# A change to a kernel

A Trainium2 kernel in raw Bass. Each change is traced through the code before it is run; then its result is given, and at the end why.

## The inputs

From the reference program:

~~~python
D_MODEL = 1024
BATCH = 1
SEQ = 256
DEPTH = 2
GRID_W = 64
CTX_LEN = 256
HEAD_DIM = 64
A_HEADS = (D_MODEL // HEAD_DIM) // 2
A_KV_HEADS = 2
A_WIDTH = A_HEADS * HEAD_DIM
B_HEADS = (D_MODEL // HEAD_DIM) // 2
B_WIDTH = B_HEADS * HEAD_DIM
DECAY_LORA = 64
ICLR_LORA = 64
GATE_LORA = 128
C_HEADS = D_MODEL // HEAD_DIM
C_KV_HEADS = 4
C_WIDTH = C_HEADS * HEAD_DIM
WINDOW = 128
Q_BLOCK = 128
D_FF = 2816
N_MOD = 9
ROPE_THETA = 10000.0
EPS = 1e-6
GN_EPS = 64e-5
NEG_BIG = -1e30
A_COLS = A_WIDTH + 2 * A_KV_HEADS * HEAD_DIM
A_SPLITS = (A_WIDTH, A_WIDTH + A_KV_HEADS * HEAD_DIM)
RWKV_COLS = 3 * B_WIDTH + 2 * DECAY_LORA + 2 * ICLR_LORA + GATE_LORA
RWKV_SPLITS = (B_WIDTH, 2 * B_WIDTH, 3 * B_WIDTH, 3 * B_WIDTH + 2 * DECAY_LORA,
               3 * B_WIDTH + 2 * DECAY_LORA + 2 * ICLR_LORA)
EVEN_COLS = A_COLS + RWKV_COLS
ODD_COLS = C_WIDTH + 2 * C_KV_HEADS * HEAD_DIM
ODD_SPLITS = (C_WIDTH, C_WIDTH + C_KV_HEADS * HEAD_DIM)
ATTN_QBLOCK = 128
def setup_inputs(seed=0):
    out = dict(first_inputs(seed))
    for name, value in second_inputs(seed + 1).items():
        if name != "x":
            out[name + "_2"] = value
    return out
def setup_inputs(seed=0):
    import zlib
    import numpy as np
    out = dict(_drawn_inputs(seed))
    spreads = {}
    factors = {'q_gain': 8.0,
     'k_gain': 8.0,
     'rwkv_w2': 4.206,
     'rwkv_k_k': 6.811,
     'rwkv_k_a': 4.948,
     'rwkv_gn_w': 8.0,
     'rwkv_gn_b': 8.0,
     'sink': 8.0,
     'l0_norm_2': 5.519,
     'l0_b_mod_2': 3.897,
     'l0_mla_q_norm_2': 8.0,
     'l0_mla_w_uq_2': 4.408,
     'l0_mla_kv_norm_2': 8.0,
     'l0_mlstm_conv_b_2': 64.0,
     'l0_mlstm_b_i_2': 63.922,
     'l0_mlstm_norm_2': 6.803,
     'l1_norm_2': 3.949,
     'l1_b_mod_2': 4.035,
     'l1_gla_norm_2': 8.0,
     'l1_na_rpb_2': 8.0}
    for name, (base, spread) in spreads.items():
        noise = np.random.default_rng([zlib.crc32(name.encode()), seed]).standard_normal(out[name].shape)
        drawn = base * np.exp(spread * noise) if base else spread * noise
        out[name] = __import__('jax').numpy.asarray(drawn.astype(out[name].dtype))
    for name, factor in factors.items():
        out[name] = (out[name] * factor).astype(out[name].dtype)
    return out
~~~

## The kernel

This version passes the check below. Parts that the changes do not touch are left out, as marked.

~~~python
from contextlib import ExitStack
import numpy as np
# ... lines 3 to 8 stand in the diff
P = 128
D = 1024
KT = D // P
TC = 256
T = 2 * TC
TT = T // P
DFF = 2816
FT = DFF // P
GRID_W = 64
HD = 64
# ... lines 19 to 21 left out
RING = 4
OUT_PARTS = (8, 7, 7)
LEVELS = (1, 2, 4, 8, 16, 32, 64)
# ... lines 25 to 28 left out
VECS = [("c", 16), ("c2", 16), ("bmod0", 72), ("bmod1", 72), ("bm0", 24), ("bm1", 24), ("qgain", 1), ("kgain", 1), ("mu", 30), ("w0", 8), ("a0", 8),
        ("kk", 4), ("ka", 4), ("rk", 4), ("gnw", 4), ("gnb", 4), ("sink", 16), ("fgain", 8),
        ("n0", 8), ("qn", 3), ("kvn", 2), ("cw", 24), ("cb", 8), ("bi", 1), ("bf", 1), ("mn", 4),
# ... lines 32 to 39 stand in the diff
    for name, n in table:
        out[name] = (at, n)
        at += n
    return out, at
MOD_BATCHES = [(0, 28), (28, 72), (72, 116), (116, 160), (160, 192)]
# ... lines 45 to 47 left out
def ffn_slabs(f):
    lo, hi = MOD_BATCHES[f + 1]
    return [(f"ffn_in{f}", 2 * FT + hi - lo), (f"ffn_out{f}", len(OUT_PARTS) * KT)]
SLABS = [("mods", MOD_BATCHES[0][1]), *ffn_slabs(0), ("even_in", 21), ("even_out", KT), *ffn_slabs(1), *ffn_slabs(2),
# ... lines 52 to 57 stand in the diff
GAIN_NORMS = [("fgain", 0, 6), ("fn", 4, 9)]
FFNS = [(ALL, 2 * KT), (ALL, 8 * KT), (ALL, 72 + 2 * KT), (LAT, 72 + 8 * KT)]
LINEARS = [("even_in", 21, 1), ("odd_in", 12, 4), ("l0_in", 30, 6), ("l1_in", 29, 7)]
RESIDUALS = [("even_out", ALL, 5 * KT), ("odd_out", LAT, 72 + 5 * KT), ("l0_out", ALL, 144 + 2 * KT),
             ("l1_out", LAT, 168 + 2 * KT)]
ATTENTIONS = ("even", "odd", "mla", "na")
def linear_copies_before(p, who):
    return 2 + sum((n + 1 - who) // 2 for _, n, _ in LINEARS[:p])
def attention_units(which):
# ... lines 67 to 70 left out
    if which == "mla":
        return [(t, b, qt) for t in range(4) for qt in range(TT) for b in range(2)]
# ... lines 73 to 81 stand in the diff
            return ctx.enter_context(nc.sbuf_tensor(name, shape, F32))
# ... lines 83 to 92 stand in the diff
        smallw = sb("small_weights", [P, NS])
        MODS = sb("modulation", [P, 192, 2])
# ... lines 95 to 100 left out
        pb = [ctx.enter_context(nc.psum_tensor(f"bank{i}", [P, 512], F32)) for i in range(8)]
        def V(name, i=0, n=1):
            return vec[:, VO[name][0] + i:VO[name][0] + i + n]
# ... lines 104 to 109 stand in the diff
        def tiles(ap, n=P):
            return ap.rearrange("p (a n) -> p a n", n=n)
# ... lines 112 to 115 left out
        def segments(cols):
            return [(s, a, b) for s, (a, b) in enumerate((CTX, LAT)) if a >= cols[0] and b <= cols[1]]
# ... lines 118 to 122 left out
        slot_full = [sem(f"slot_full{i}") for i in range(RING)]
# ... lines 124 to 137 stand in the diff
        values_ready = sem("values_by_token_ready")
# ... lines 139 to 147 left out
        def take(pe, n, i=None, per=0):
# ... lines 149 to 154 stand in the diff
            act.wait_ge(loaded, 16 * 4)
# ... lines 156 to 161 stand in the diff
            dve.memset(epsb[:, 0:1], EPS)
# ... lines 163 to 169 left out
        def mods_scalar(act):
            act.activation(conds[:, :, :].rearrange("p c k -> p (c k)"), V("c", 0, 4 * KT), ACT.Silu).then_inc(conds_ready, 1)
        def mod_product(pe, w, kt, cond, column):
            return pe.matmul(pb[7][:, column], w[:, kt * P:(kt + 1) * P], conds[:, cond, 2 * kt:2 * kt + 2],
                             start=kt == 0, stop=kt == KT - 1)
# ... lines 175 to 199 left out
        def square_tiles(act, cols, x_ready, x0):
            a, b = cols
            for kt in range(KT):
                if x_ready is not None:
                    act.wait_ge(x_ready, x0 + kt)
                act.activation(SQ[:, kt, a:b], X[:, kt, a:b], ACT.Square).then_inc(squared, 1)
        def root(act, cols, bank, place):
            a, b = cols
# ... lines 208 to 224 stand in the diff
                pe.wait_ge(squared, place * KT + kt + 1)
                mm = pe.matmul(pb[bank][:, a:b], C("ones"), SQ[:, kt, a:b], start=kt == 0, stop=kt == KT - 1)
# ... lines 227 to 229 left out
        def norm_vector(dve, n):
            (a, b), _, _, bank, place = NORMS[n]
            dve.wait_ge(rooted, place + 1)
# ... lines 233 to 239 stand in the diff
            root(act, LAT, bank, place)
        def gain_norm_tensor(pe, g):
            sum_squares(pe, LAT, *GAIN_NORMS[g][1:])
        def gain_norm_vector(dve, g):
            gain, bank, place = GAIN_NORMS[g]
            a, b = LAT
            dve.wait_ge(rooted, place + 1)
            dve.reciprocal(pb[bank + 1][:, a:b], WORK[:, 0, a:b])
            dve.drain()
            for kt in range(KT):
                dve.scalar_tensor_tensor(out=X[:, kt, a:b], in0=X[:, kt, a:b], scalar=V(gain, kt),
# ... lines 251 to 289 stand in the diff
            with dve.Fori(0, KT // 4) as i:
                for k in range(4):
                    dve.wait_ge(slab_done, i * (4 * slabs_each) + (n0 + slabs_each * (k + 1)))
                    for s, p, q in segments(cols):
                        x = X[:, bass.ds(i * 4 + k, 1), p:q].rearrange("p o t -> p (o t)")
                        g = MODS[:, bass.ds(i * 4 + (gate + k), 1), s:s + 1].rearrange("p o t -> p (o t)")
                        ins = dve.scalar_tensor_tensor(out=x, in0=pb[bank0 + k][:, p:q], scalar=g, in1=x,
                                                       op0=ALU.mult, op1=ALU.add)
                    ins.then_inc(added, 1)
        def residual_tensor(pe, r):
            stage, (a, b), _ = RESIDUALS[r]
            pe.wait_ge(mixer_ready, r + 1)
            with pe.Fori(0, KT // 4) as i:
                for k in range(4):
                    w = take(pe, SLAB_AT[stage][0] + k, i, 4)
                    pe.wait_ge(mixer_added, i * 4 + (r * KT + k + 1))
                    for kt in range(KT):
                        mm = pe.matmul(pb[k][:, a:b], w[:, kt * P:(kt + 1) * P], H[:, kt, a:b], start=kt == 0,
                                       stop=kt == KT - 1)
                    mm.then_inc(slab_done, 1)
# ... lines 310 to 376 stand in the diff
            if which == "even":
# ... lines 378 to 391 left out
        def attend_tensor(pe, a):
            which, u0 = ATTENTIONS[a], units_before(a)
# ... lines 394 to 397 left out
            for it in range(n + 3):
# ... lines 399 to 416 left out
                if 0 <= u < n:
                    _, nk, _, ch = attention_operands(which, *units[u])
# ... lines 419 to 426 left out
        def attend_vector(dve, a):
# ... lines 428 to 434 stand in the diff
                    t, b, qt = units[it]
                    nk = attention_operands(which, t, b, qt)[1]
# ... lines 437 to 443 stand in the diff
                        bias = WORK[:, 0:8, :].rearrange("p a (b k) -> p (a b) k", k=TC)[:, it, :]
                        dve.tensor_tensor(sc[:, TC:T], sc[:, TC:T], bias, ALU.add)
# ... lines 446 to 465 left out
                            dve.scalar_tensor_tensor(out=st[:, 1:2], in0=C("padkeys"), scalar=st[:, 4:5],
                                                     in1=st[:, 1:2], op0=ALU.mult, op1=ALU.add)
# ... lines 468 to 506 left out
        qk_normed, qk_turned = sem("head_normed"), sem("head_rotated_half_ready")
        values_turned = sem("values_transposed")
        q_turned, q_rotated, k_turned = sem("query_half_ready"), sem("queries_rotated"), sem("key_half_ready")
# ... lines 510 to 512 left out
        mq_turned, mq_rotated, mk_turned = sem("mla_query_half_ready"), sem("mla_queries_rotated"), sem("mla_key_half_ready")
# ... lines 514 to 523 stand in the diff
                dve.tensor_tensor(x[:, TC:T], scratch[:, i, 0:TC], scratch[:, i, TC:T], ALU.add)
# ... lines 525 to 529 left out
        def even_heads_scalar(act):
# ... lines 531 to 534 left out
            for i in range(5):
                act.wait_ge(qk_summed, i + 1)
                act.activation(WORK[:, i, :], pb[i][:, :], ACT.Sqrt, bias=epsb[:, 1:2] if i < 4 else epsb[:, 0:1],
                               scale=1.0 if i < 4 else 1.0 / HD).then_inc(qk_rooted, 1)
            act.wait_ge(values_turned, 1)
            act.activation(WORK[:, 12:16, 0:P], tiles(pb[5][:, :]), ACT.Copy).then_inc(values_ready, 1)
        def even_heads_tensor(pe):
# ... lines 542 to 549 left out
            for i in range(5):
                pe.wait_ge(qk_normed, i + 1)
                pe.matmul(pb[i][:, TC:T], C("rot"), BIG[:, i, TC:T], start=True, stop=True).then_inc(qk_turned, 1)
        def even_heads_vector(dve):
            for i in range(5):
                dve.wait_ge(qk_rooted, i + 1)
                dve.reciprocal(pb[i][:, :], WORK[:, i, :])
                dve.drain()
# ... lines 558 to 564 stand in the diff
            all_copied(pe, 1, 1)
            for i in range(8):
                pe.matmul(pb[i][:, TC:T], C("rot"), BIG[:, i, TC:T], start=True, stop=True).then_inc(q_turned, 1)
            pe.wait_ge(q_rotated, 1)
            for i in range(2):
                pe.matmul(pb[i][:, TC:T], C("rot"), BIG[:, 8 + i, TC:T], start=True, stop=True).then_inc(k_turned, 1)
# ... lines 571 to 579 stand in the diff
            for tt in range(TT):
# ... lines 581 to 636 left out
        def mla_heads_vector(dve):
# ... lines 638 to 644 left out
            dve.wait_ge(slab_done, UP0 + 6)
# ... lines 646 to 655 stand in the diff
            pool.dma_start(WORK[:, 0:8, :].rearrange("p a b -> p (a b)"), nabias).then_inc(nab_loaded, 16)
# ... lines 657 to 684 left out
        RR = WORK[:, 0:4, :]
# ... lines 686 to 692 stand in the diff
        shifted, ranks_ready = sem("tokens_shifted"), sem("low_ranks_ready")
        kk_squared, kk_summed, kk_rooted, kk_ready = (sem(f"removal_key_{x}") for x in ("squared", "summed", "rms", "ready"))
# ... lines 695 to 701 left out
        x_ready, x_copied = sem("off_block_product_ready"), sem("off_block_product_copied")
# ... lines 703 to 775 left out
        def wkv_group_tensor(pe, d, j, g):
            AL_, BE_, KA_ = FACTORS[g % 2]
# ... lines 778 to 852 left out
        def wkv_scalar(act):
# ... lines 854 to 858 left out
            def decays(g):
                AL_, _, KA_ = FACTORS[g % 2]
# ... lines 861 to 909 left out
        def wkv_factors(pool, g):
            d, j = g // 4, g % 4
            AL_, BE_, KA_ = FACTORS[g % 2]
# ... lines 913 to 927 left out
            if g == 4:
# ... lines 929 to 934 stand in the diff
                    wkv_group_vector(dve, d, j, 4 * d + j)
# ... lines 936 to 954 left out
                    dve.drain().then_inc(state_ready, 1)
# ... lines 956 to 962 stand in the diff
            strict, incl = C("su" if d == 0 else "sl"), C("iu" if d == 0 else "il")
            one, one_t = (C("ml", 0, P), C("mu", 0, P)) if d == 0 else (C("mu", 0, P), C("ml", 0, P))
# ... lines 965 to 1053 left out
        ACOL = WORK[:, 10, 0:TT * ROWS].rearrange("p (t r) -> p t r", r=ROWS)
# ... lines 1055 to 1115 left out
                    dve.tensor_tensor(tiles(RD), tiles(pb[0][:, :]), over(C("nu" if d == 0 else "nl"), TT), ALU.add)\
# ... lines 1117 to 1275 left out
        def gla_tensor(pe):
# ... lines 1277 to 1283 left out
            def pairs(u):
                g, hb = u // 2, u % 2
                d, j, rows = g // 2, g % 2, slice(HD * hb, HD * hb + HD)
                QC, QL = QC2[g % 2], QL2[g % 2]
# ... lines 1288 to 1360 left out
        def gla_vector(dve):
            dve.memset(ONES_ROW, 1.0)
            def log_spans(g):
                d, j = g // 2, g % 2
                hk, hq = (0, 1) if d == 0 else (1, 0)
                QC, QL = QC2[g % 2], QL2[g % 2]
# ... lines 1367 to 1390 left out
            def factors(g):
                d, j = g // 2, g % 2
                hk, hq = (0, 1) if d == 0 else (1, 0)
                QC, QL = QC2[g % 2], QL2[g % 2]
# ... lines 1395 to 1519 left out
        @block.scalar
# ... lines 1521 to 1565 stand in the diff
            sp.dma_start(vec[:, :], vecs).then_inc(loaded, 16)
            sp.dma_start(X[:, :, :], xin).then_inc(loaded, 16)
            sp.dma_start(cst[:, :], consts).then_inc(loaded, 16)
            sp.dma_start(smallw[:, :], small).then_inc(loaded, 16)
            def load(n, src, i=None, per=0):
                free = n - RING + 1
                if i is not None:
                    sp.wait_ge(slab_done, i * per + free)
# ... lines 1574 to 1578 left out
            for stage, count in SLABS + [("ffn_out", 0)]:
# ... lines 1580 to 1582 left out
                first = RING if n == 0 else 0
# ... lines 1584 to 1605 left out
def shape_constants():
# ... lines 1607 to 1637 left out
    for name, bases in (("me", (64,)), ("mo", (0,)), ("mk", (0, 64))):
        cos, sin = np.ones((P, TC), np.float32), np.zeros((P, TC), np.float32)
# ... lines 1640 to 1646 left out
    start = np.clip(q % GRID_W - 8, 0, GRID_W - 16)
# ... lines 1648 to 1656 stand in the diff
    odd = heads([h for q in range(2) for j in range(4) for h in (8 * q + j, 8 * q + 4 + j)])
    slabs_k, slabs_f = [], []
# ... lines 1659 to 1663 left out
    mods = np.concatenate([tiled(w) for w in (a["w_mod"][0], a["w_mod"][1], a["l0_w_mod_2"], a["l1_w_mod_2"])], 0)
# ... lines 1665 to 1671 stand in the diff
        out = np.zeros((w.shape[0], len(cols)), np.float32)
# ... lines 1673 to 1695 left out
        cols = np.concatenate([q, none(32)] if h % 2 == 0 else [q[64:], none(32), q[:64]])
# ... lines 1697 to 1722 left out
         "fn": col(a["final_norm_2"])}
# ... lines 1724 to 1738 stand in the diff
    laid = lay_out({n: np.asarray(x) for n, x in inputs.items()})
    nc = bacc.Bacc("TRN2", target_bir_lowering=False, num_devices=1)
    arrays, args = {}, []
    for name in INPUTS:
        arrays[name] = np.ascontiguousarray(laid[name])
        args.append(nc.dram_tensor(name, arrays[name].shape, F32, kind="ExternalInput").ap())
# ... lines 1745 to 1748 left out
~~~

## The check

Each version is built for the chip and then run in the instruction-level simulator with its race detector on. The run must end, and the outputs must be finite and agree with the reference within bounds. A version can fail by a data race, a semaphore race, a deadlock, NaN or inf, wrong values, a read of memory that it has not written, or a refusal by the build. The simulator fills memory that was never written with NaN and refuses most reads of bytes that still belong to an earlier tile.

## Change 1, to the kernel above

~~~diff
--- before.py
+++ after.py
@@ -3,6 +3,7 @@
 import concourse.bass as bass
 from concourse import mybir
 F32 = mybir.dt.float32
+F32R = mybir.dt.float32r
 ALU = mybir.AluOpType
 ACT = mybir.ActivationFunctionType
 AX = mybir.AxisListType
@@ -32,8 +33,9 @@
         ("n1", 8), ("bg", 4), ("gln", 4), ("fn", 8)]
 CONSTS = [("ident", P), ("ones", P), ("blk", P), ("rot", P), ("rotm", P), ("ident64", 64), ("sel_i", 64),
           ("sel_f", 64), ("mu", 7 * P), ("ml", 7 * P), ("su", P), ("sl", P), ("iu", P), ("il", P),
-          ("nu", P), ("nl", P), ("cosa", TC), ("sina", TC), ("cosme", TC), ("sinme", TC), ("cosmo", TC),
-          ("sinmo", TC), ("cosmk", TC), ("sinmk", TC), ("wmask", 2 * TC), ("namask", 2 * TC), ("reset", T), ("padkeys", 1)]
+          ("nu", P), ("nl", P), ("cosa", TC), ("sina", TC), ("padkeys", 1)]
+TABLES = [("reset", T), ("wmask", 2 * TC), ("cosme", TC), ("sinme", TC), ("cosmo", TC), ("sinmo", TC), ("cosmk", TC),
+          ("sinmk", TC), ("namask", 2 * TC)]
 SMALL = [("w2", 512), ("a2", 512), ("g2", 512), ("wg", 256)]
 def offsets(table):
     at, out = 0, {}
@@ -52,6 +54,10 @@
          ("odd_in", 12), ("odd_out", KT), *ffn_slabs(3), ("l0_in", 30), ("mla_up", 6), ("l0_out", KT), ("l1_in", 29),
          ("l1_out", KT)]
 SLAB_AT, N_SLABS = offsets(SLABS)
+SPLIT_AT, N_SPLITS = offsets([(stage, 2 * FT if stage.startswith("ffn_in") else n) for stage, n in SLABS
+                              if stage.startswith("ffn") or stage.endswith("_in")])
+VECTOR_SPLIT_AT, _ = offsets([(stage, n if stage.startswith("ffn_out") else n - 2) for stage, (_, n) in SPLIT_AT.items()])
+FIRST_SPLITS = [stage for stage in SPLIT_AT if not stage.startswith("ffn_out")]
 NORMS = [(ALL, 0, KT, 0, 0), (ALL, 3 * KT, 4 * KT, 0, 1), (ALL, 6 * KT, 7 * KT, 4, 2),
          (ALL, 72, 72 + KT, 0, 3), (ALL, 72 + 3 * KT, 72 + 4 * KT, 0, 4), (LAT, 72 + 6 * KT, 72 + 7 * KT, 4, 5),
          (ALL, 144, 144 + KT, 2, 7), (ALL, 168, 168 + KT, 4, 8)]
@@ -73,9 +79,10 @@
     return [(t, b, qt) for t in range(4) for qt in (2, 3) for b in range(2)]
 def units_before(a):
     return sum(len(attention_units(which)) for which in ATTENTIONS[:a])
-def build(nc, xin, ctx2, stream_k, stream_f, vecs, consts, small, nabias, out):
+def build(nc, xin, ctx2, stream_k, stream_f, vecs, consts, tables, small, nabias, out):
     VO, NV = offsets(VECS)
     CO, NCST = offsets(CONSTS)
+    TO, _ = offsets(TABLES)
     SO, NS = offsets(SMALL)
     with ExitStack() as ctx:
         def sb(name, shape):
@@ -83,10 +90,15 @@
         def sem(name):
             return ctx.enter_context(nc.semaphore(name))
         X = sb("residual_stream", [P, KT, T])
+        with ExitStack() as shared:
+            H_HI = shared.enter_context(nc.sbuf_tensor("input_hi", [P, KT, T], F32R))
+            HID = shared.enter_context(nc.sbuf_tensor("hidden_hi_lo", [P, 58, T], F32R))
+            SPLIT = shared.enter_context(nc.sbuf_tensor("weights_hi_lo", [P, 2, 2, D], F32R))
+        H_LO = HID[:, 30 + 20:30 + 28, :]
         H = sb("mixer_io", [P, KT, T])
         BIG = sb("projections", [P, 30, T])
         WORK = sb("work", [P, 28, T])
-        SPARE = sb("spare_tiles", [P, 2, T])
+        SPARE = sb("spare_tiles", [P, 8, T])
         ring = sb("weight_ring", [P, RING, D])
         vec = sb("vectors", [P, NV])
         cst = sb("constants", [P, NCST])
@@ -104,6 +116,11 @@
         def C(name, i=0, n=None):
             o, w = CO[name]
             return cst[:, o + i:o + i + (w if n is None else n)]
+        def TAB(name, i=0, n=None):
+            first = {"cosme": "cosme", "sinme": "cosme", "cosmo": "cosme", "sinmo": "cosme", "cosmk": "cosme",
+                     "sinmk": "cosme"}.get(name, name)
+            o, w = TO[name][0] - TO[first][0] + 3 * T, TO[name][1]
+            return SPARE[:, :, :].rearrange("p a t -> p (a t)")[:, o + i:o + i + (w if n is None else n)]
         def S(name, p0, p1, i, n):
             o = SO[name][0]
             return smallw[p0:p1, o + i:o + i + n]
@@ -124,14 +141,21 @@
         slab_done = sem("slab_multiplied")
         conds_ready = sem("silu_of_condition_ready")
         mods_ready = sem("modulation_ready")
+        hi_ready = sem("weights_hi_ready")
+        split_ready = sem("weights_lo_ready")
+        first_ready = sem("first_weights_lo_ready")
+        tables_loaded = sem("tables_loaded")
         squared = sem("tile_squared")
         summed = sem("squares_summed")
         rooted = sem("rms_ready")
         scaled = sem("tile_scaled")
         modulated = sem("tile_modulated")
+        input_split = sem("tile_split")
         copied = [sem("tile_copied_by_scalar"), sem("tile_copied_by_vector")]
         gated = sem("gate_tile_silu")
         hidden = sem("hidden_tile_ready")
+        hidden_hi = sem("hidden_tile_hi_ready")
+        hidden_split = sem("hidden_tile_lo_ready")
         ffn_added = sem("ffn_tile_added")
         mixer_added = sem("mixer_tile_added")
         heads_ready = sem("heads_ready")
@@ -149,6 +173,28 @@
             full = 16 * (n // RING + 1)
             pe.wait_ge(slot_full[n % RING], full if i is None else i * (16 * per // RING) + full)
             return ring[:, n % RING, :]
+        def split_hi(act, place, n, words=D, i=None, per=0):
+            w = take(act, n, i, per)
+            act.activation(SPLIT[:, place % 2, 0, 0:words], w[:, 0:words], ACT.Copy).then_inc(hi_ready, 1)
+        def split_lo(eng, place, n, count, words=D, ready=split_ready):
+            eng.wait_ge(hi_ready, count)
+            eng.tensor_tensor(SPLIT[:, place % 2, 1, 0:words], ring[:, n % RING, 0:words],
+                              SPLIT[:, place % 2, 0, 0:words].bitcast(F32), ALU.subtract).then_inc(ready, 1)
+        def first_splits_scalar(act, stage):
+            names = list(SPLIT_AT)
+            if stage != names[0]:
+                last = names[names.index(stage) - 1]
+                act.wait_ge(slab_done, sum(SLAB_AT[last]))
+            for k in range(2):
+                split_hi(act, k, SLAB_AT[stage][0] + k)
+        def first_splits_gpsimd(pool, stage):
+            for k in range(2):
+                split_lo(pool, k, SLAB_AT[stage][0] + k, SPLIT_AT[stage][0] + k + 1, D, first_ready)
+        def split_product(pe, out, place, q, x_hi, x_lo, first, last):
+            w = slice(q * P, (q + 1) * P)
+            pe.matmul(out, SPLIT[:, place % 2, 0, w], x_hi, start=first, stop=False)
+            pe.matmul(out, SPLIT[:, place % 2, 0, w], x_lo, start=False, stop=False)
+            return pe.matmul(out, SPLIT[:, place % 2, 1, w], x_hi, start=False, stop=last)
         def setup_scalar(act):
             act.sem_inc(copied[0], 2)
             act.sem_inc(gated, 2)
@@ -156,6 +202,7 @@
             act.wait_ge(prepared, 1)
         def setup_vector(dve):
             dve.sem_inc(copied[1], 2)
+            dve.sem_inc(split_ready, 2)
             dve.sem_inc(hidden, 2)
             dve.sem_inc(ffn_added, 4)
             dve.sem_inc(mixer_added, 4)
@@ -208,17 +255,21 @@
             act.wait_ge(summed, place + 1)
             act.activation(WORK[:, 0, a:b], pb[bank][:, a:b], ACT.Sqrt, bias=epsb[:, 0:1], scale=1.0 / D)\
                .then_inc(rooted, 1)
-        def norm_scalar(act, n, x_ready=None, x0=0):
+        NORMED = WORK[:, 12:20, :]
+        def norm_scalar(act, n, stage, x_ready=None, x0=0):
             cols, shift, scale, bank, place = NORMS[n]
+            a, b = cols
             square_tiles(act, cols, x_ready, x0)
             root(act, cols, bank, place)
+            first_splits_scalar(act, stage)
             act.wait_ge(mods_ready, (1, 2, 2, 3, 3, 4, 4, 5)[n])
             for kt in range(KT):
                 act.wait_ge(scaled, place * KT + kt + 1)
                 for s, p, q in segments(cols):
-                    ins = act.activation(H[:, kt, p:q], H[:, kt, p:q], ACT.Identity,
-                                         bias=MODS[:, shift + kt, s:s + 1], scale=MODS[:, scale + kt, s:s + 1])
-                ins.then_inc(modulated, 1)
+                    act.activation(NORMED[:, kt, p:q], NORMED[:, kt, p:q], ACT.Identity,
+                                   bias=MODS[:, shift + kt, s:s + 1], scale=MODS[:, scale + kt, s:s + 1])
+                act.drain()
+                act.activation(H_HI[:, kt, a:b], NORMED[:, kt, a:b], ACT.Copy).then_inc(modulated, 1)
         def sum_squares(pe, cols, bank, place):
             a, b = cols
             for kt in range(KT):
@@ -233,7 +284,11 @@
             dve.reciprocal(pb[bank + 1][:, a:b], WORK[:, 0, a:b])
             dve.drain()
             for kt in range(KT):
-                dve.tensor_tensor(H[:, kt, a:b], X[:, kt, a:b], pb[bank + 1][:, a:b], ALU.mult).then_inc(scaled, 1)
+                dve.tensor_tensor(NORMED[:, kt, a:b], X[:, kt, a:b], pb[bank + 1][:, a:b], ALU.mult).then_inc(scaled, 1)
+            for kt in range(KT):
+                dve.wait_ge(modulated, n * KT + kt + 1)
+                dve.tensor_tensor(H_LO[:, kt, a:b], NORMED[:, kt, a:b], H_HI[:, kt, a:b].bitcast(F32), ALU.subtract)\
+                   .then_inc(input_split, 1)
         def gain_norm_scalar(act, g, x_ready, x0):
             _, bank, place = GAIN_NORMS[g]
             square_tiles(act, LAT, x_ready, x0)
@@ -251,39 +306,52 @@
                                          in1=pb[bank + 1][:, a:b], op0=ALU.mult, op1=ALU.mult).then_inc(scaled, 1)
         def linear_tensor(pe, p):
             stage, n, norm = LINEARS[p]
-            n0 = SLAB_AT[stage][0]
             def product(m, i=None):
-                w = take(pe, n0 + m, i, RING)
+                c = VECTOR_SPLIT_AT[stage][0] + m + 1
+                pe.wait_ge(split_ready, c if i is None else i * 4 + c)
                 c = linear_copies_before(p, m % 2) - 2 + m // 2 + 1
                 pe.wait_ge(copied[m % 2], c if i is None else i * 2 + c)
                 for kt in range(KT):
                     if m == 0:
-                        pe.wait_ge(modulated, norm * KT + kt + 1)
-                    mm = pe.matmul(pb[m % 4][:, :], w[:, kt * P:(kt + 1) * P], H[:, kt, :], start=kt == 0,
-                                   stop=kt == KT - 1)
+                        pe.wait_ge(input_split, norm * KT + kt + 1)
+                    mm = split_product(pe, pb[m % 4][:, :], m, kt, H_HI[:, kt, :], H_LO[:, kt, :], kt == 0, kt == KT - 1)
                 mm.then_inc(slab_done, 1)
+            pe.wait_ge(first_ready, 2 * FIRST_SPLITS.index(stage) + 2)
             with pe.Fori(0, n // 4) as i:
                 for k in range(4):
                     product(k, i)
             for m in range(n // 4 * 4, n):
                 product(m)
-        def linear_copies(eng, copy, p, who):
+        def linear_steps(eng, p, step):
+            n = LINEARS[p][1]
+            turns = (n - 2) // 4
+            with eng.Fori(0, turns) as i:
+                for k in range(4):
+                    step(k, i)
+            for m in range(4 * turns, n):
+                step(m, None)
+        def linear_out(m, i):
+            return BIG[:, m, :] if i is None else BIG[:, bass.ds(i * 4 + m, 1), :].rearrange("p o t -> p (o t)")
+        def linear_scalar(act, p):
             stage, n, _ = LINEARS[p]
-            def one(m, i=None):
-                d = SLAB_AT[stage][0] + m + 1
-                eng.wait_ge(slab_done, d if i is None else i * 4 + d)
-                dst = BIG[:, m, :] if i is None else BIG[:, bass.ds(i * 4 + m, 1), :].rearrange("p o t -> p (o t)")
-                copy(dst, pb[m % 4][:, :]).then_inc(copied[who], 1)
-            with eng.Fori(0, n // 4) as i:
-                for k in range(who, 4, 2):
-                    one(k, i)
-            for m in range(n // 4 * 4, n):
-                if m % 2 == who:
-                    one(m)
-        def linear_scalar(act, p):
-            linear_copies(act, lambda d, s: act.activation(d, s, ACT.Copy), p, 0)
+            n0 = SLAB_AT[stage][0]
+            def step(m, i):
+                act.wait_ge(slab_done, n0 + m + 1 if i is None else i * 4 + (n0 + m + 1))
+                if i is not None or m + 2 < n:
+                    split_hi(act, m, n0 + m + 2, D, i, 4)
+                if m % 2 == 0:
+                    act.activation(linear_out(m, i), pb[m % 4][:, :], ACT.Copy).then_inc(copied[0], 1)
+            linear_steps(act, p, step)
         def linear_vector(dve, p):
-            linear_copies(dve, dve.tensor_copy, p, 1)
+            stage, n, _ = LINEARS[p]
+            n0, s0 = SLAB_AT[stage][0], SPLIT_AT[stage][0]
+            def step(m, i):
+                if i is not None or m + 2 < n:
+                    split_lo(dve, m, n0 + m + 2, s0 + m + 3 if i is None else i * 4 + (s0 + m + 3))
+                if m % 2:
+                    dve.wait_ge(slab_done, n0 + m + 1 if i is None else i * 4 + (n0 + m + 1))
+                    dve.tensor_copy(linear_out(m, i), pb[m % 4][:, :]).then_inc(copied[1], 1)
+            linear_steps(dve, p, step)
         def all_copied(eng, p, who):
             eng.wait_ge(copied[who], linear_copies_before(p + 1, who))
         def add_tiles(dve, cols, gate, slabs_each, n0, bank0, added):
@@ -310,67 +378,125 @@
         def residual_vector(dve, r):
             stage, cols, gate = RESIDUALS[r]
             add_tiles(dve, cols, gate, 1, SLAB_AT[stage][0], 0, mixer_added)
+        GATE, HIDDEN = WORK[:, 14:16, :], WORK[:, 16:18, :]
+        def slab_in_turn(k, per):
+            return k // 2 * per // 2 + k % 2
+        def mod_in_turn(k):
+            return k // 2 * 4 + 2 + k % 2
         def ffn_turns(f):
-            n, t, out = SLAB_AT[f"ffn_in{f}"][0], f * FT, []
+            n, t, out = SLAB_AT[f"ffn_in{f}"][0], 0, []
             for turns, cond in FFN_RUNS[f]:
                 per = 4 if cond is None else 8
                 out.append((turns, cond, per, n, t))
                 n, t = n + per * turns, t + 2 * turns
             return out
+        def ffn_loop(eng, f, turn):
+            runs = ffn_turns(f)
+            for r, (turns, cond, per, n, t) in enumerate(runs):
+                turns -= r == len(runs) - 1
+                with eng.Fori(0, turns) as i:
+                    turn(i, per, n, t)
+            turn(None, per, n + per * turns, t + 2 * turns)
         def ffn_tensor(pe, f):
             a, b = FFNS[f][0]
-            norm, m0 = (0, 2, 3, 5)[f], 0
+            stage = f"ffn_in{f}"
+            norm, m0, s0 = (0, 2, 3, 5)[f], 0, VECTOR_SPLIT_AT[stage][0]
             pe.wait_ge(mods_ready, f + 1)
-            for turns, cond, per, n0, t0 in ffn_turns(f):
+            pe.wait_ge(first_ready, 2 * FIRST_SPLITS.index(stage) + 2)
+            for turns, cond, per, n0, t in ffn_turns(f):
+                t0 = f * FT + t
                 with pe.Fori(0, turns) as i:
                     for k in range(4):
-                        w = take(pe, n0 + k * per // 4, i, per)
+                        pe.wait_ge(split_ready, i * 4 + (s0 + 2 * t + k + 1))
                         pe.wait_ge(hidden if k % 2 else gated, i * 2 + (t0 + k // 2 + 1))
                         for kt in range(KT):
                             if k == 0:
-                                pe.wait_ge(modulated, norm * KT + kt + 1)
-                            mm = pe.matmul(pb[k][:, a:b], w[:, kt * P:(kt + 1) * P], H[:, kt, a:b], start=kt == 0,
-                                           stop=kt == KT - 1)
+                                pe.wait_ge(input_split, norm * KT + kt + 1)
+                            mm = split_product(pe, pb[k][:, a:b], k, kt, H_HI[:, kt, a:b], H_LO[:, kt, a:b], kt == 0,
+                                               kt == KT - 1)
                         mm.then_inc(slab_done, 1)
-                        if cond is not None:
-                            w = take(pe, n0 + 2 * k + 1, i, per)
-                            for kt in range(KT):
-                                mm = mod_product(pe, w, kt, cond, bass.ds(i * 8 + (m0 + 2 * k), 2))
-                            mm.then_inc(slab_done, 1)
+                        if k % 2 and cond is not None:
+                            for m in (k - 1, k):
+                                w = take(pe, n0 + mod_in_turn(m), i, per)
+                                for kt in range(KT):
+                                    mm = mod_product(pe, w, kt, cond, bass.ds(i * 8 + (m0 + 2 * m), 2))
+                                mm.then_inc(slab_done, 1)
                 m0 += 8 * turns
-            n0 = SLAB_AT[f"ffn_out{f}"][0]
-            pe.wait_ge(hidden, 2 + (f + 1) * FT)
+            s0 = VECTOR_SPLIT_AT[f"ffn_out{f}"][0]
             pe.wait_ge(mods_ready, f + 2)
             with pe.Fori(0, KT // 4) as i:
                 for k in range(4):
                     pe.wait_ge(ffn_added, i * 4 + (f * KT + k + 1))
                     t = 0
                     for part, n in enumerate(OUT_PARTS):
-                        w = take(pe, n0 + len(OUT_PARTS) * k + part, i, 4 * len(OUT_PARTS))
+                        s = len(OUT_PARTS) * k + part
+                        pe.wait_ge(split_ready, i * 4 * len(OUT_PARTS) + (s0 + s + 3))
                         for q in range(n):
-                            mm = pe.matmul(pb[4 + k][:, a:b], w[:, q * P:(q + 1) * P], BIG[:, t, a:b], start=t == 0,
-                                           stop=t == FT - 1)
+                            if k == 0:
+                                pe.wait_ge(hidden_split, f * FT + t + 1)
+                            mm = split_product(pe, pb[4 + k][:, a:b], s, q, HID[:, t, a:b], HID[:, FT + t, a:b], t == 0,
+                                               t == FT - 1)
                             t += 1
                         mm.then_inc(slab_done, 1)
+        def out_slabs(f):
+            n0 = SLAB_AT[f"ffn_out{f}"][0]
+            return [(n0 + s, OUT_PARTS[s % len(OUT_PARTS)] * P) for s in range(len(OUT_PARTS) * KT)]
+        def hidden_tile(t, i, a, b):
+            return HID[:, t, a:b] if i is None else HID[:, bass.ds(i * 2 + t, 1), a:b].rearrange("p o t -> p (o t)")
         def ffn_scalar(act, f):
             a, b = FFNS[f][0]
-            for turns, _, per, n0, t0 in ffn_turns(f):
-                with act.Fori(0, turns) as i:
-                    for j in range(2):
-                        act.wait_ge(slab_done, i * per + (n0 + j * per // 2 + 1))
-                        act.wait_ge(hidden, i * 2 + (t0 + j + 1))
-                        act.activation(WORK[:, j, a:b], pb[2 * j][:, a:b], ACT.Silu).then_inc(gated, 1)
+            slabs = out_slabs(f)
+            def turn(i, per, n, t):
+                at = (lambda c, step: c) if i is None else (lambda c, step: i * step + c)
+                for k in range(4):
+                    act.wait_ge(slab_done, at(n + slab_in_turn(k, per) + 1, per))
+                    if i is None and k >= 2:
+                        split_hi(act, k, *slabs[k - 2])
+                    else:
+                        split_hi(act, k, n + slab_in_turn(k + 2, per), D, i, per)
+                    j = k // 2
+                    if k % 2 == 0:
+                        act.wait_ge(hidden, at(f * FT + t + j + 1, 2))
+                        act.activation(GATE[:, j, a:b], pb[2 * j][:, a:b], ACT.Silu).then_inc(gated, 1)
+                    else:
+                        act.wait_ge(hidden, at(2 + f * FT + t + j + 1, 2))
+                        act.activation(hidden_tile(t + j, i, a, b), HIDDEN[:, j, a:b], ACT.Copy).then_inc(hidden_hi, 1)
+            ffn_loop(act, f, turn)
+            for s in range(2, len(slabs)):
+                act.wait_ge(slab_done, slabs[s - 2][0] + 1)
+                split_hi(act, s, *slabs[s])
         def ffn_vector(dve, f):
             (a, b), gate = FFNS[f]
-            for turns, _, per, n0, t0 in ffn_turns(f):
-                with dve.Fori(0, turns) as i:
-                    for j in range(2):
-                        dve.wait_ge(slab_done, i * per + (n0 + j * per // 2 + per // 4 + 1))
-                        dve.wait_ge(gated, i * 2 + (2 + t0 + j + 1))
-                        h = BIG[:, bass.ds(i * 2 + (t0 - f * FT + j), 1), a:b].rearrange("p o t -> p (o t)")
-                        dve.tensor_tensor(h, WORK[:, j, a:b], pb[2 * j + 1][:, a:b], ALU.mult).then_inc(hidden, 1)
+            slabs, s0, s1 = out_slabs(f), SPLIT_AT[f"ffn_in{f}"][0], SPLIT_AT[f"ffn_out{f}"][0]
+            def turn(i, per, n, t):
+                at = (lambda c, step: c) if i is None else (lambda c, step: i * step + c)
+                for k in range(4):
+                    if i is None and k >= 2:
+                        split_lo(dve, k, slabs[k - 2][0], s1 + k - 1, slabs[k - 2][1])
+                    else:
+                        split_lo(dve, k, n + slab_in_turn(k + 2, per), at(s0 + 2 * t + k + 3, 4))
+                    if k % 2:
+                        j = k // 2
+                        dve.drain()
+                        dve.wait_ge(slab_done, at(n + slab_in_turn(k, per) + 1, per))
+                        dve.wait_ge(gated, at(2 + f * FT + t + j + 1, 2))
+                        dve.tensor_tensor(HIDDEN[:, j, a:b], GATE[:, j, a:b], pb[k][:, a:b], ALU.mult).then_inc(hidden, 1)
+                        dve.wait_ge(hidden_hi, at(f * FT + t + j + 1, 2))
+                        dve.tensor_tensor(hidden_tile(FT + t + j, i, a, b), HIDDEN[:, j, a:b],
+                                          hidden_tile(t + j, i, a, b).bitcast(F32), ALU.subtract).then_inc(hidden_split, 1)
+            ffn_loop(dve, f, turn)
             mods_vector(dve, f + 1, SLAB_AT[f"ffn_out{f}"][0])
-            add_tiles(dve, (a, b), gate, len(OUT_PARTS), SLAB_AT[f"ffn_out{f}"][0], 4, ffn_added)
+            for s in range(2, len(slabs) + 2):
+                if s < len(slabs):
+                    split_lo(dve, s, slabs[s][0], s1 + s + 1, slabs[s][1])
+                if (s - 1) % len(OUT_PARTS) == 0:
+                    kt = (s - 1) // len(OUT_PARTS) - 1
+                    dve.wait_ge(slab_done, slabs[s - 2][0] + 1)
+                    for q, p, r in segments((a, b)):
+                        ins = dve.scalar_tensor_tensor(out=X[:, kt, p:r], in0=pb[4 + kt % 4][:, p:r],
+                                                       scalar=MODS[:, gate + kt, q:q + 1], in1=X[:, kt, p:r],
+                                                       op0=ALU.mult, op1=ALU.add)
+                    ins.then_inc(ffn_added, 1)
         def attention_operands(which, t, b, qt):
             q0, nk = qt * P, (TC if qt < 2 else T)
             rows = slice(HD * b, HD * b + HD)
@@ -428,7 +554,10 @@
             which, u0 = ATTENTIONS[a], units_before(a)
             units = attention_units(which)
             n = len(units)
+            if which == "odd":
+                dve.wait_ge(tables_loaded, 16 * 2)
             if which == "na":
+                dve.wait_ge(tables_loaded, 16 * 4)
                 dve.wait_ge(nab_loaded, 16)
             for it in range(n + 4):
                 if it < n:
@@ -437,7 +566,7 @@
                     sc, st = score_bank[it % 3], stat[:, it % 3, :]
                     dve.wait_ge(scores_ready, u0 + it + 1)
                     if which in ("odd", "na"):
-                        mask = C("wmask" if which == "odd" else "namask", (qt - 2) * TC, TC)
+                        mask = TAB("wmask" if which == "odd" else "namask", (qt - 2) * TC, TC)
                         dve.tensor_tensor(sc[:, TC:T], sc[:, TC:T], mask, ALU.add)
                         dve.drain()
                     if which == "na":
@@ -514,10 +643,10 @@
         def rotate(dve, jobs, scale, scratch, turned):
             for i, (x, bank, cos, sin) in enumerate(jobs):
                 tmp = scratch[:, i, :]
-                dve.scalar_tensor_tensor(out=tmp[:, 0:TC], in0=x[:, TC:T], scalar=scale, in1=C(cos), op0=ALU.mult,
+                dve.scalar_tensor_tensor(out=tmp[:, 0:TC], in0=x[:, TC:T], scalar=scale, in1=cos, op0=ALU.mult,
                                          op1=ALU.mult)
                 dve.wait_ge(turned, i + 1)
-                dve.scalar_tensor_tensor(out=tmp[:, TC:T], in0=bank[:, TC:T], scalar=scale, in1=C(sin), op0=ALU.mult,
+                dve.scalar_tensor_tensor(out=tmp[:, TC:T], in0=bank[:, TC:T], scalar=scale, in1=sin, op0=ALU.mult,
                                          op1=ALU.mult)
             dve.drain()
             for i, (x, _, _, _) in enumerate(jobs):
@@ -558,7 +687,7 @@
                 dve.scalar_tensor_tensor(out=BIG[:, i, :], in0=BIG[:, i, :], scalar=V("qgain" if i < 4 else "kgain"),
                                          in1=pb[i][:, :], op0=ALU.mult, op1=ALU.mult).then_inc(qk_normed, 1)
             dve.drain()
-            rotate(dve, [(BIG[:, i, :], pb[i], "cosa", "sina") for i in range(5)], 1.0, WORK[:, 0:5, :], qk_turned)
+            rotate(dve, [(BIG[:, i, :], pb[i], C("cosa"), C("sina")) for i in range(5)], 1.0, WORK[:, 0:5, :], qk_turned)
             dve.drain().then_inc(heads_ready, 1)
         def odd_heads_tensor(pe):
             all_copied(pe, 1, 0)
@@ -571,9 +700,9 @@
             turn_values(pe, BIG[:, 10:12, :], 2, 2).then_inc(values_turned, 1)
         def odd_heads_vector(dve):
             all_copied(dve, 1, 0)
-            rotate(dve, [(BIG[:, i, :], pb[i], "cosa", "sina") for i in range(8)], HD ** -0.5, WORK[:, 0:8, :], q_turned)
+            rotate(dve, [(BIG[:, i, :], pb[i], C("cosa"), C("sina")) for i in range(8)], HD ** -0.5, WORK[:, 0:8, :], q_turned)
             dve.drain().then_inc(q_rotated, 1)
-            rotate(dve, [(BIG[:, 8 + i, :], pb[i], "cosa", "sina") for i in range(2)], 1.0, WORK[:, 0:2, :], k_turned)
+            rotate(dve, [(BIG[:, 8 + i, :], pb[i], C("cosa"), C("sina")) for i in range(2)], 1.0, WORK[:, 0:2, :], k_turned)
             dve.drain().then_inc(heads_ready, 1)
         def odd_heads_scalar(act):
             act.wait_ge(values_turned, 2)
@@ -646,10 +775,12 @@
             for t in range(4):
                 dve.tensor_copy(WORK[:, 16 + t, :], pb[4 + t][:, :]).then_inc(v_copied, 1)
             dve.wait_ge(q_copied, 8)
-            rotate(dve, [(WORK[:, h, :], pb[h], "cosmo" if h % 2 else "cosme", "sinmo" if h % 2 else "sinme")
+            dve.wait_ge(tables_loaded, 16 * 3)
+            rotate(dve, [(WORK[:, h, :], pb[h], TAB("cosmo" if h % 2 else "cosme"),
+                          TAB("sinmo" if h % 2 else "sinme"))
                          for h in range(8)], 1.0, WORK[:, 20:28, :], mq_turned)
             dve.drain().then_inc(mq_rotated, 1)
-            rotate(dve, [(BIG[:, 29, :], pb[0], "cosmk", "sinmk")], 1.0, WORK[:, 20:21, :], mk_turned)
+            rotate(dve, [(BIG[:, 29, :], pb[0], TAB("cosmk"), TAB("sinmk"))], 1.0, WORK[:, 20:21, :], mk_turned)
             dve.drain().then_inc(heads_ready, 1)
         def na_heads_gpsimd(pool):
             pool.wait_ge(modulated, 8 * KT)
@@ -686,7 +817,7 @@
         VTOK = WORK[:, 4:8, :]
         TOK = WORK[:, 8:11, :]
         SIG, CUM, AA, EX = (WORK[:, 11 + i, :] for i in range(4))
-        FACTORS = [[WORK[:, 15 + i, :] for i in range(3)], [SPARE[:, 0, :], SPARE[:, 1, :], BIG[:, 4, :]]]
+        FACTORS = [[WORK[:, 15 + i, :] for i in range(3)], [SPARE[:, i, :] for i in range(3)]]
         STATE = [tiles(WORK[:, 18 + i, 0:4 * HD], HD) for i in range(2)]
         MT, MB, TI, TTI, XS = ([WORK[:, 18 + 5 * hb + i, :] for hb in range(2)] for i in range(5))
         NGH = [BIG[:, 28 + hb, :] for hb in range(2)]
@@ -929,6 +1060,7 @@
                 pool.wait_ge(state_ready, NCH)
             pool.tensor_tensor(RR[:, j, :], BIG[:, R_ + j, :], EX, ALU.mult).then_inc(factors_ready, 1)
         def wkv_vector(dve):
+            dve.wait_ge(tables_loaded, 16)
             wkv_decay_sums(dve, 0)
             for d in range(2):
                 for j in range(4):
@@ -956,7 +1088,7 @@
         def wkv_decay_sums(dve, g):
             step = 1 if g < 4 else -1
             dve.wait_ge(rates_ready, g + 1)
-            dve.tensor_tensor_scan(CUM[:, ::step], C("reset"), SIG[:, ::step], 0.0, ALU.mult, ALU.add)
+            dve.tensor_tensor_scan(CUM[:, ::step], TAB("reset"), SIG[:, ::step], 0.0, ALU.mult, ALU.add)
             dve.drain()
             dve.tensor_tensor(SIG, CUM, SIG, ALU.subtract).then_inc(decay_summed, 1)
         def wkv_group_vector(dve, d, j, g):
@@ -1521,45 +1653,62 @@
         def _(act):
             setup_scalar(act)
             mods_scalar(act)
-            norm_scalar(act, 0)
+            norm_scalar(act, 0, "ffn_in0")
             ffn_scalar(act, 0)
-            norm_scalar(act, 1, ffn_added, 4 + 1)
+            norm_scalar(act, 1, "even_in", ffn_added, 4 + 1)
             linear_scalar(act, 0)
             even_heads_scalar(act)
             attend_scalar(act, 0)
             wkv_features_scalar(act)
             wkv_scalar(act)
             wkv_readout_scalar(act)
-            norm_scalar(act, 2, mixer_added, 4 + 1)
+            norm_scalar(act, 2, "ffn_in1", mixer_added, 4 + 1)
             ffn_scalar(act, 1)
-            norm_scalar(act, 3, ffn_added, 4 + KT + 1)
+            norm_scalar(act, 3, "ffn_in2", ffn_added, 4 + KT + 1)
             ffn_scalar(act, 2)
-            norm_scalar(act, 4, ffn_added, 4 + 2 * KT + 1)
+            norm_scalar(act, 4, "odd_in", ffn_added, 4 + 2 * KT + 1)
             linear_scalar(act, 1)
             odd_heads_scalar(act)
             attend_scalar(act, 1)
-            norm_scalar(act, 5, mixer_added, 4 + KT + 1)
+            norm_scalar(act, 5, "ffn_in3", mixer_added, 4 + KT + 1)
             ffn_scalar(act, 3)
             gain_norm_scalar(act, 0, ffn_added, 4 + 3 * KT + 1)
             act.wait_ge(ctx2_loaded, 16)
-            norm_scalar(act, 6, scaled, GAIN_NORMS[0][2] * KT + 1)
+            norm_scalar(act, 6, "l0_in", scaled, GAIN_NORMS[0][2] * KT + 1)
             linear_scalar(act, 2)
             mla_heads_scalar(act)
             attend_scalar(act, 2)
             mlstm_scalar(act)
             readout_scalar(act, 0)
-            norm_scalar(act, 7, mixer_added, 4 + 2 * KT + 1)
+            norm_scalar(act, 7, "l1_in", mixer_added, 4 + 2 * KT + 1)
             linear_scalar(act, 3)
             na_heads_scalar(act)
             attend_scalar(act, 3)
             gla_scalar(act)
             readout_scalar(act, 1)
             gain_norm_scalar(act, 1, mixer_added, 4 + 3 * KT + 1)
+        def load_table(pool, first, last, stage):
+            a, b = TO[first][0], sum(TO[last])
+            pool.wait_ge(slab_done, sum(SLAB_AT[stage]))
+            pool.dma_start(SPARE[:, :, :].rearrange("p a t -> p (a t)")[:, 3 * T:3 * T + b - a], tables[:, a:b])\
+                .then_inc(tables_loaded, 16)
         @block.gpsimd
         def _(pool):
+            first_splits_gpsimd(pool, "ffn_in0")
+            first_splits_gpsimd(pool, "even_in")
+            load_table(pool, "reset", "reset", "even_in")
             wkv_gpsimd(pool)
+            first_splits_gpsimd(pool, "ffn_in1")
+            first_splits_gpsimd(pool, "ffn_in2")
+            first_splits_gpsimd(pool, "odd_in")
+            load_table(pool, "wmask", "wmask", "odd_in")
             pool.wait_ge(scaled, 5 * KT)
             pool.dma_start(X[:, :, 0:TC], ctx2).then_inc(ctx2_loaded, 16)
+            first_splits_gpsimd(pool, "ffn_in3")
+            first_splits_gpsimd(pool, "l0_in")
+            load_table(pool, "cosme", "sinmk", "l0_in")
+            first_splits_gpsimd(pool, "l1_in")
+            load_table(pool, "namask", "namask", "l1_in")
             na_heads_gpsimd(pool)
         @block.sync
         def _(sp):
@@ -1648,9 +1797,7 @@
     inside = (k % GRID_W >= start) & (k % GRID_W < start + 16)
     c["namask"] = halves(np.where(inside, 0, NEG))
     c["reset"] = np.broadcast_to(np.arange(T)[None, :] % CHUNK != 0, (P, T))
-    out = np.concatenate([np.asarray(c[n], np.float32) for n, _ in CONSTS], 1)
-    assert out.shape == (P, offsets(CONSTS)[1])
-    return np.ascontiguousarray(out)
+    return [np.concatenate([np.asarray(c[n], np.float32) for n, _ in names], 1) for names in (CONSTS, TABLES)]
 def lay_out(a):
     heads = lambda order: np.concatenate([np.arange(h * HD, h * HD + HD) for h in order])
     even = heads([h for t in range(4) for h in (t, 4 + t)])
@@ -1665,7 +1812,7 @@
     def ffn(f, w_in, w_out):
         w_in = tiled(w_in.reshape(D, 2, FT, P).transpose(0, 2, 1, 3).reshape(D, 2 * DFF))
         m = mods[slice(*MOD_BATCHES[f + 1])]
-        slabs_k.append(np.stack([w_in[:len(m)], m], 1).reshape(-1, P, D))
+        slabs_k.append(np.stack([w_in[:len(m)].reshape(-1, 2, P, D), m.reshape(-1, 2, P, D)], 1).reshape(-1, P, D))
         slabs_k.append(w_in[len(m):])
         slabs_f.append(w_out.reshape(FT, P, KT, P).transpose(2, 1, 0, 3).reshape(KT, P, DFF))
     def padded(w, cols):
@@ -1724,15 +1871,16 @@
     wg = np.zeros((P, 256), np.float32)
     wg[0:16], wg[32:48] = a["l1_gla_w_gate_2"][0], a["l1_gla_w_gate_2"][1]
     small = np.concatenate([a["rwkv_w2"][0].reshape(P, 512), a["rwkv_a2"][0].reshape(P, 512), a["rwkv_g2"][0], wg], 1)
+    consts, tables = shape_constants()
     tok = lambda x: x[0].T.reshape(KT, P, TC).transpose(1, 0, 2)
     q, k = np.arange(TC)[:, None], np.arange(TC)[None, :]
     bias = a["l1_na_rpb_2"][:, k // GRID_W - q // GRID_W + 7, np.clip(k % GRID_W - q % GRID_W + 15, 0, 30)]
     bias = np.stack([bias[2 * t + b, (qt - 2) * P:(qt - 1) * P] for t, b, qt in attention_units("na")], 1)
     return {"xin": np.concatenate([tok(a["ctx"]), tok(a["x"])], 2), "ctx2": tok(a["ctx_2"]),
             "stream_k": np.concatenate(slabs_k, 0), "stream_f": np.concatenate(slabs_f, 0),
-            "vecs": np.concatenate([v[n] for n, _ in VECS], 1), "consts": shape_constants(), "small": small,
+            "vecs": np.concatenate([v[n] for n, _ in VECS], 1), "consts": consts, "tables": tables, "small": small,
             "nabias": bias.reshape(P, -1)}
-INPUTS = ["xin", "ctx2", "stream_k", "stream_f", "vecs", "consts", "small", "nabias"]
+INPUTS = ["xin", "ctx2", "stream_k", "stream_f", "vecs", "consts", "tables", "small", "nabias"]
 def kernel(**inputs):
     import concourse.bacc as bacc
     from concourse.bass_utils import run_bass_kernel_spmd
~~~

### Trace

1. Hunks in order.
 - F32R dtype. Nine tables leave CONSTS for TABLES.
 - SPLIT_AT, VECTOR_SPLIT_AT and FIRST_SPLITS count split slabs.
 - H_HI, HID and SPLIT are allocated in an inner stack that closes. H, BIG, WORK and SPARE (now 8 tiles) then take those bytes.
 - TAB reads tables from SPARE.
 - Seven new semaphores: hi_ready, split_ready, first_ready, tables_loaded, input_split, hidden_hi, hidden_split.
 - The split helpers, the norm through NORMED, linear, ffn, table waits, FACTORS[1], engine programs and host layout follow.

2. Space. H_HI is 8·2 KiB = 16 KiB, as is H. HID is 58 tiles = 116 KiB, which is BIG (60) plus WORK (56). SPLIT is 2·2·4 KiB = 16 KiB, which is SPARE's 8 tiles. The constants drop 6977−3905 = 3072 words = 12288 bytes; SPARE grows 6·2048 = 12288 bytes. The total is unchanged, so it fits as before.

3. The alias map. HID[0:30] is BIG and HID[30:58] is WORK. H_LO = HID[50:58] is WORK[20:28]. The hidden tiles use HID[0:22] (hi) and HID[22:44] (lo, up to WORK[13]). GATE is WORK[14:16], HIDDEN is WORK[16:18], NORMED is WORK[12:20]. During an FFN the live sets 0–43, 44–47 and 50–57 are disjoint. NORMED overlaps GATE, but GATE is first written after slab 0, whose products wait on `input_split` for all eight kt, after NORMED's last reader. Closed.

4. Operands. Every F32R operand is written as F32R: ACT Copy writes H_HI, SPLIT hi and HID hi; tensor_tensor writes each lo. Both matmul operands are F32R, with 256 or 512 output columns in one bank. GpSimd touches only SBUF in `split_lo`. The Trainium skill does not give a rule for fp32r rounding; nothing printed offends.

5. Norm chain. DVE writes NORMED and increments `scaled`; ACT scales in place, drains, writes H_HI and increments `modulated`; DVE waits `n * KT + kt + 1`, writes H_LO and increments `input_split`. For n=7 that gives 57..64. PE waits on `input_split`, which follows both halves. The reciprocal in pb[bank+1] is read before `scaled`, so PE's overwrite is ordered as well.

6. Split counts in linear, n=21. `turns` = 19//4 = 4, so the loop covers m=0..15 and splits slabs up to 17; the tail m=16,17,18 splits 18,19,20. For n=30, 7 turns reach slab 29 and the tail splits none. hi_ready for slab m+2 is s0+m+3, the right ordinal. PE waits split_ready at V+m+1: with the preset 2 and DVE splits starting at slab 2, slab m is split when the count is V+2+(m−1) = V+m+1. Slabs 0 and 1 come under `first_ready`, 2·index+2, and GpSimd calls the stages in FIRST_SPLITS order. Each semaphore has one incrementing engine. No semaphore race here.

7. Is SPLIT overwritten while PE reads it? `split_hi` of m+2 follows the wait for slab m's completion; `split_lo` follows that hi. The ring slot of slab m is reloaded only after its product, which needed both split reads. This holds.

8. FFN order with per=8. PE takes slabs 0,1, mods 2,3, slabs 4,5, mods 6,7; the host stacks pairs as two weights then two mods, and `slab_in_turn` gives 0,1,4,5, with 8,9 for k=4,5. At a run boundary 8,9 are the next run's first two slabs whatever its `per`. ACT at k=0 waits for slab 0 done before taking slab 4, whose load needs exactly that. All mod batches of the FFNs (44,44,44,32) are even.

9. Can a turn deadlock? ACT k=0: split 2, gate. ACT k=1: slab 1, split 3, then waits on hidden. DVE k=0,1: lo of 2 and 3, then slab 1 and gated, HIDDEN, then waits on hidden_hi. ACT supplies hidden_hi after hidden only. PE's k=2 needs split 2 and an older gate. No cycle. GATE reuse waits on hidden t+j+1, meaning tile t+j−2 is finished.

10. Last turn and ffn_out. k=2,3 split out slabs 0,1 with hi counts s1+1, s1+2. VECTOR_SPLIT_AT counts 42 for ffn_in and 24 for ffn_out; PE waits s0+s+3, matching preset 2. In the add loop s=4 handles kt 0 after slab 2, and s=25 handles kt 7 after slab 23. `ffn_added` keeps its preset of 4. The removed hidden wait is replaced by `hidden_split` per t, which implies the hi tile. The mods_ready wait before pb[7] is kept.

11. Where is SQ? Its line is left out. After an FFN, ACT's last `split_hi` waits for slab 21 (kt 7, tiles 0..7); then squares start on ffn_added while slabs 22,23 may still read hi tiles 8..21 and lo tiles HID[30:44], that is WORK[0:14]. An SQ in WORK[0:14] would race; one in BIG[22:30] or from WORK[14] upward would not. Undecidable from the print. Another norm write into WORK, `root`, waits on `summed`, which PE raises after ffn_out.

12. Tables in SPARE. They start at tile 3; the widest, 1536 words, ends at word 3072 of 4096. FACTORS[1] holds tiles 0..2, so the two are disjoint. Each load waits until the linear stage's slabs are multiplied, so SPLIT is dead. The next hi write into SPARE follows `square_tiles`, whose mixer_added wait comes after the attention or wkv that read the table. DVE waits 16, 32, 48, 64 in the program order of the loads, and each load is issued only after the previous wait was passed, so no two are in flight on one semaphore.

13. GpSimd order. Splits for ffn_in0 and even_in, the reset load, wkv, splits, wmask, ctx2, splits, cos tables, splits, namask, nabias: each waits only on earlier ACT or PE work. ACT's ctx2 wait comes after FFN 3, and ffn_in3's splits do not depend on it. nabias into WORK[0:8] starts later than before and meets neither NORMED nor H_LO.

14. Host order of `tables` in build, INPUTS and lay_out agrees.

15. Weighing. No certain fault was found. The riskiest access is the lo half over WORK during ffn_out against the next norm's writes. For NORMED and WORK[0] it is closed by `act.wait_ge(summed, place + 1)`; for SQ the line is unseen. A pass is forecast, with a data race as the runner-up.

Verdict before the run: it passes the check (chance of passing: 73 in 100).

### Result

The version passed the check.

## Why change 1 passed

A near version failed with a semaphore race:

~~~text
SemaphoreRace: DVE (I-8663) increments semaphore 113:weights_lo_ready from 2 to 3 and is not ordered after PE (I-192)'s wait for it >= 2, which can be met by Pool (I-16182) (incremented it to 2) and also by this update: on hardware the wait may pass after either.
~~~

From that version to this one (the hunks that bear on the fault; one other is left out):

~~~diff
--- before.py
+++ after.py
@@ -57,4 +57,6 @@
 SPLIT_AT, N_SPLITS = offsets([(stage, 2 * FT if stage.startswith("ffn_in") else n) for stage, n in SLABS
                               if stage.startswith("ffn") or stage.endswith("_in")])
+VECTOR_SPLIT_AT, _ = offsets([(stage, n if stage.startswith("ffn_out") else n - 2) for stage, (_, n) in SPLIT_AT.items()])
+FIRST_SPLITS = [stage for stage in SPLIT_AT if not stage.startswith("ffn_out")]
 NORMS = [(ALL, 0, KT, 0, 0), (ALL, 3 * KT, 4 * KT, 0, 1), (ALL, 6 * KT, 7 * KT, 4, 2),
          (ALL, 72, 72 + KT, 0, 3), (ALL, 72 + 3 * KT, 72 + 4 * KT, 0, 4), (LAT, 72 + 6 * KT, 72 + 7 * KT, 4, 5),
@@ -142,4 +144,5 @@
         hi_ready = sem("weights_hi_ready")
         split_ready = sem("weights_lo_ready")
+        first_ready = sem("first_weights_lo_ready")
         tables_loaded = sem("tables_loaded")
         squared = sem("tile_squared")
@@ -174,8 +177,8 @@
             w = take(act, n, i, per)
             act.activation(SPLIT[:, place % 2, 0, 0:words], w[:, 0:words], ACT.Copy).then_inc(hi_ready, 1)
-        def split_lo(eng, place, n, count, words=D):
+        def split_lo(eng, place, n, count, words=D, ready=split_ready):
             eng.wait_ge(hi_ready, count)
             eng.tensor_tensor(SPLIT[:, place % 2, 1, 0:words], ring[:, n % RING, 0:words],
-                              SPLIT[:, place % 2, 0, 0:words].bitcast(F32), ALU.subtract).then_inc(split_ready, 1)
+                              SPLIT[:, place % 2, 0, 0:words].bitcast(F32), ALU.subtract).then_inc(ready, 1)
         def first_splits_scalar(act, stage):
             names = list(SPLIT_AT)
@@ -187,5 +190,5 @@
         def first_splits_gpsimd(pool, stage):
             for k in range(2):
-                split_lo(pool, k, SLAB_AT[stage][0] + k, SPLIT_AT[stage][0] + k + 1)
+                split_lo(pool, k, SLAB_AT[stage][0] + k, SPLIT_AT[stage][0] + k + 1, D, first_ready)
         def split_product(pe, out, place, q, x_hi, x_lo, first, last):
             w = slice(q * P, (q + 1) * P)
@@ -200,4 +203,5 @@
         def setup_vector(dve):
             dve.sem_inc(copied[1], 2)
+            dve.sem_inc(split_ready, 2)
             dve.sem_inc(hidden, 2)
             dve.sem_inc(ffn_added, 4)
@@ -304,5 +308,5 @@
             stage, n, norm = LINEARS[p]
             def product(m, i=None):
-                c = SPLIT_AT[stage][0] + m + 1
+                c = VECTOR_SPLIT_AT[stage][0] + m + 1
                 pe.wait_ge(split_ready, c if i is None else i * 4 + c)
                 c = linear_copies_before(p, m % 2) - 2 + m // 2 + 1
@@ -313,4 +317,5 @@
                     mm = split_product(pe, pb[m % 4][:, :], m, kt, H_HI[:, kt, :], H_LO[:, kt, :], kt == 0, kt == KT - 1)
                 mm.then_inc(slab_done, 1)
+            pe.wait_ge(first_ready, 2 * FIRST_SPLITS.index(stage) + 2)
             with pe.Fori(0, n // 4) as i:
                 for k in range(4):
@@ -395,6 +400,8 @@
         def ffn_tensor(pe, f):
             a, b = FFNS[f][0]
-            norm, m0, s0 = (0, 2, 3, 5)[f], 0, SPLIT_AT[f"ffn_in{f}"][0]
+            stage = f"ffn_in{f}"
+            norm, m0, s0 = (0, 2, 3, 5)[f], 0, VECTOR_SPLIT_AT[stage][0]
             pe.wait_ge(mods_ready, f + 1)
+            pe.wait_ge(first_ready, 2 * FIRST_SPLITS.index(stage) + 2)
             for turns, cond, per, n0, t in ffn_turns(f):
                 t0 = f * FT + t
@@ -416,5 +423,5 @@
                                 mm.then_inc(slab_done, 1)
                 m0 += 8 * turns
-            s0 = SPLIT_AT[f"ffn_out{f}"][0]
+            s0 = VECTOR_SPLIT_AT[f"ffn_out{f}"][0]
             pe.wait_ge(mods_ready, f + 2)
             with pe.Fori(0, KT // 4) as i:
@@ -424,5 +431,5 @@
                     for part, n in enumerate(OUT_PARTS):
                         s = len(OUT_PARTS) * k + part
-                        pe.wait_ge(split_ready, i * 4 * len(OUT_PARTS) + (s0 + s + 1))
+                        pe.wait_ge(split_ready, i * 4 * len(OUT_PARTS) + (s0 + s + 3))
                         for q in range(n):
                             if k == 0:
~~~

The easiest place to break is the count that tells PE a weight's lo half is written, because Pool makes the lo halves of slabs 0 and 1 of each stage in `FIRST_SPLITS` and DVE makes all the others.

In the near version both raised `split_ready`. The message's wait for 2 fits PE's wait at k=1 of the first FFN turn (likely). DVE's split of slab 2 needs only `hi_ready` 3. ACT raises that after slab 0's product, and that product needed Pool's first increment alone. Nothing therefore puts Pool's second `split_lo` before DVE's increment. DVE could have lifted the count from 1 to 2, and PE could have read slab 1's lo half unwritten. That wrong read was not run; the message reports the unordered increment.

Here Pool passes `first_ready`, and PE does `pe.wait_ge(first_ready, 2 * FIRST_SPLITS.index(stage) + 2)` before the loop. `split_ready` is raised by DVE alone: preset 2, then one per slab in `VECTOR_SPLIT_AT`. For slab m of 2 or more in a `FIRST_SPLITS` stage, DVE's increment brings the count to V+2+(m−1) = V+m+1, exactly the number PE waits for.

The rule behind the message: an increment that a wait does not count, but by which the wait can also be met, must be ordered after that wait or after the increments that the wait counts, so such increments from two engines need one of these orders where a wait counts only some of them.

On a chip. No chip run of this version is shown, and a pass in the simulator leaves that open.

The trace in hindsight. The forecast was right, and step 6 decided it: "Each semaphore has one incrementing engine", with the V+m+1 count and `first_ready` for slabs 0 and 1. Step 10's `s0+s+3` agrees with preset 2.

Step 13 is false in "each waits only on earlier ACT or PE work": Pool also has `pool.wait_ge(scaled, 5 * KT)`, and DVE raises `scaled` in `norm_vector`. Its conclusion stands.

Step 11 rested on the left-out SQ line. The pass shows that the simulator found no race there; where SQ lies stays unprinted. The other recounted numbers hold: 12288 bytes, 42 and 24 splits, kt 7 at s=25.

To carry over. When the work behind one counting semaphore is divided between two engines, check whether the second engine's increment can arrive before the first engine's last one; if nothing orders it after that one or after the wait that counts that one, look for a semaphore per engine and recount each wait.
